# Tensor engine schedule of the opening loop: placing the x transposes and the modulation-column matmuls among the first GEMM group's products

A Trainium2 kernel in raw Bass, reviewed for correctness before it was run.

## The reference

~~~python
import jax, jax.numpy as jnp
from jax import lax
import numpy as np
D_MODEL = 2048
BATCH = 1
SEQ = 1024
DEPTH = 1
POOL_WINDOWS = (2, 4, 8, 16)
POOL_GROUPS = 4
POOL_GROUP_DIM = D_MODEL // 8
POOL_WIDTH = POOL_GROUPS * POOL_GROUP_DIM
MAX_POOL_WINDOW = 16
HEAD_DIM = 64
N_Q_HEADS = D_MODEL // 128
N_KV_HEADS = 4
Q_PER_KV = N_Q_HEADS // N_KV_HEADS
ATTN_WIDTH = N_Q_HEADS * HEAD_DIM
KV_WIDTH = N_KV_HEADS * HEAD_DIM
WINDOW = 128
BLOCK = 128
N_BRANCHES = 2
DEEPNORM_ALPHA = (2 * DEPTH) ** 0.25
DEEPNORM_BETA = (8 * DEPTH) ** -0.25
LN_EPS = 1e-5
OFF_PGATE = POOL_WIDTH
OFF_Q = 2 * POOL_WIDTH
OFF_K = OFF_Q + ATTN_WIDTH
OFF_V = OFF_K + KV_WIDTH
OFF_AGATE = OFF_V + KV_WIDTH
OFF_MERGE = OFF_AGATE + ATTN_WIDTH
N_IN = OFF_MERGE + N_BRANCHES * D_MODEL
kernel_name = "hybrid_pool_swa_sink_gated_deepnorm"
def _layernorm(x, g, b):
    xf = x.astype(jnp.float32)
    mu = jnp.mean(xf, axis=-1, keepdims=True)
    var = jnp.mean(jnp.square(xf - mu), axis=-1, keepdims=True)
    return ((xf - mu) * lax.rsqrt(var + LN_EPS) * g + b).astype(x.dtype)
def _pool_mixer(p, w_grp, scale):
    B, S, _ = p.shape
    cs = jnp.cumsum(p.astype(jnp.float32), axis=1)
    cs = jnp.pad(cs, ((0, 0), (MAX_POOL_WINDOW, 0), (0, 0)))
    pos = jnp.arange(S)
    pooled = []
    for g, w in enumerate(POOL_WINDOWS):
        lo, hi = g * POOL_GROUP_DIM, (g + 1) * POOL_GROUP_DIM
        win_sum = cs[:, MAX_POOL_WINDOW:, lo:hi] - cs[:, MAX_POOL_WINDOW - w:MAX_POOL_WINDOW - w + S, lo:hi]
        count = jnp.minimum(pos + 1, w).astype(jnp.float32)[None, :, None]
        pooled.append(win_sum / count)
    pooled = jnp.concatenate(pooled, axis=-1).astype(p.dtype) - p
    pooled = pooled.reshape(B, S, POOL_GROUPS, POOL_GROUP_DIM)
    mixed = jnp.einsum('bsgc,gcd->bsgd', pooled, w_grp).reshape(B, S, POOL_WIDTH)
    return mixed * scale
def _sliding_window_attention(q, k, v, sinks):
    B, S, _ = q.shape
    nb = S // BLOCK
    qb = q.reshape(B, nb, BLOCK, N_KV_HEADS, Q_PER_KV, HEAD_DIM)
    kb = k.reshape(B, nb, BLOCK, N_KV_HEADS, HEAD_DIM)
    vb = v.reshape(B, nb, BLOCK, N_KV_HEADS, HEAD_DIM)
    def with_prev(t):
        prev = jnp.pad(t[:, :-1], ((0, 0), (1, 0), (0, 0), (0, 0), (0, 0)))
        return jnp.concatenate([prev, t], axis=2)
    kw, vw = with_prev(kb), with_prev(vb)
    scores = jnp.einsum('bnqhgd,bnkhd->bnhgqk', qb, kw).astype(jnp.float32) * (HEAD_DIM ** -0.5)
    qi = jnp.arange(BLOCK)[:, None]
    kj = jnp.arange(2 * BLOCK)[None, :]
    rel = BLOCK + qi - kj
    band = (rel >= 0) & (rel < WINDOW)
    key_pos = jnp.arange(nb)[:, None] * BLOCK - BLOCK + kj
    valid = band[None] & (key_pos >= 0)[:, None, :]
    scores = jnp.where(valid[None, :, None, None], scores, -jnp.inf)
    sink = sinks.astype(jnp.float32).reshape(N_KV_HEADS, Q_PER_KV)[None, None, :, :, None, None]
    m = jnp.maximum(jnp.max(scores, axis=-1, keepdims=True), sink)
    e = jnp.exp(scores - m)
    probs = (e / (jnp.sum(e, axis=-1, keepdims=True) + jnp.exp(sink - m))).astype(v.dtype)
    o = jnp.einsum('bnhgqk,bnkhd->bnqhgd', probs, vw)
    return o.reshape(B, S, ATTN_WIDTH)
def _layer(x, c, w_ada, b_ada, w_in, w_pool_grp, pool_scale, sinks, w_pool_up, w_attn_up, w_out, ln_g, ln_b):
    mod = jax.nn.silu(c) @ w_ada + b_ada
    shift, scale, gate = jnp.split(mod, 3, axis=-1)
    u = x * (1 + scale[:, None, :]) + shift[:, None, :]
    h = u @ w_in
    p_in, p_gate, q, k, v, a_gate, g_merge = jnp.split(
        h, [OFF_PGATE, OFF_Q, OFF_K, OFF_V, OFF_AGATE, OFF_MERGE], axis=-1)
    y_pool = _pool_mixer(p_in, w_pool_grp, pool_scale) * jax.nn.silu(p_gate)
    y_attn = _sliding_window_attention(q, k, v, sinks) * jax.nn.silu(a_gate)
    g_pool, g_attn = jnp.split(jax.nn.sigmoid(g_merge), N_BRANCHES, axis=-1)
    merged = g_pool * (y_pool @ w_pool_up) + g_attn * (y_attn @ w_attn_up)
    out = merged @ w_out
    return _layernorm(DEEPNORM_ALPHA * x + gate[:, None, :] * out, ln_g, ln_b)
def setup_inputs(seed: int = 0) -> dict:
    key = jax.random.key(seed)
    ks = jax.random.split(key, 14)
    D = D_MODEL
    f32 = jnp.float32
    nrm = lambda k, shape, s: jax.random.normal(k, shape, f32) * s
    col_scale = jnp.ones((N_IN,), f32).at[OFF_V:OFF_AGATE].set(DEEPNORM_BETA)
    return {
        "x": nrm(ks[0], (BATCH, SEQ, D), 1.0),
        "c": nrm(ks[1], (BATCH, D), 1.0),
        "w_ada": nrm(ks[2], (DEPTH, D, 3 * D), D ** -0.5),
        "b_ada": nrm(ks[3], (DEPTH, 3 * D), 0.02),
        "w_in": nrm(ks[4], (DEPTH, D, N_IN), D ** -0.5) * col_scale,
        "w_pool_grp": nrm(ks[5], (DEPTH, POOL_GROUPS, POOL_GROUP_DIM, POOL_GROUP_DIM), POOL_GROUP_DIM ** -0.5),
        "pool_scale": 1.0 + nrm(ks[6], (DEPTH, POOL_WIDTH), 0.1),
        "sinks": nrm(ks[7], (DEPTH, N_Q_HEADS), 1.0),
        "w_pool_up": nrm(ks[8], (DEPTH, POOL_WIDTH, D), POOL_WIDTH ** -0.5 * DEEPNORM_BETA),
        "w_attn_up": nrm(ks[9], (DEPTH, ATTN_WIDTH, D), ATTN_WIDTH ** -0.5 * DEEPNORM_BETA),
        "w_out": nrm(ks[10], (DEPTH, D, D), D ** -0.5 * DEEPNORM_BETA),
        "ln_g": 1.0 + nrm(ks[11], (DEPTH, D), 0.05),
        "ln_b": nrm(ks[12], (DEPTH, D), 0.02),
    }
def reference(x, c, w_ada, b_ada, w_in, w_pool_grp, pool_scale, sinks, w_pool_up, w_attn_up, w_out, ln_g, ln_b):
    for l in range(DEPTH):
        x = _layer(x, c, w_ada[l], b_ada[l], w_in[l], w_pool_grp[l], pool_scale[l], sinks[l],
                   w_pool_up[l], w_attn_up[l], w_out[l], ln_g[l], ln_b[l])
    return x
_drawn_inputs = setup_inputs
def setup_inputs(seed=0):
    import zlib
    import numpy as np
    out = dict(_drawn_inputs(seed))
    spreads = {}
    factors = {'b_ada': 8.0, 'pool_scale': 6.125, 'sinks': 8.0, 'ln_b': 2.909}
    for name, (base, spread) in spreads.items():
        noise = np.random.default_rng([zlib.crc32(name.encode()), seed]).standard_normal(out[name].shape)
        drawn = base * np.exp(spread * noise) if base else spread * noise
        out[name] = __import__('jax').numpy.asarray(drawn.astype(out[name].dtype))
    for name, factor in factors.items():
        out[name] = (out[name] * factor).astype(out[name].dtype)
    return out
~~~

## The kernel before

This version passed the check below.

Parts that the change does not touch are left out, as marked.

~~~python
from contextlib import ExitStack
import concourse.bass as bass
from concourse import mybir
F32 = mybir.dt.float32
F32R = mybir.dt.float32r
ALU = mybir.AluOpType
ACT = mybir.ActivationFunctionType
AX = mybir.AxisListType
P = 128
D = 2048
S = 1024
NK = D // P
POOL_WINDOWS = (2, 4, 8, 16)
PAD = 16
PW = 1024
AW = 1024
KVW = 256
HD = 64
BLK = 128
NB = S // BLK
QG = 4
OFF_PGATE = PW
OFF_Q = 2 * PW
OFF_K = OFF_Q + AW
OFF_V = OFF_K + KVW
OFF_AGATE = OFF_V + KVW
OFF_MERGE = OFF_AGATE + AW
ALPHA = 2.0 ** 0.25
EPS = 1e-5
MASKED = -1e30
GC = 256
HS = S // 2
NPAIR = 8
RING = 4
G_V, G_PIN, G_SILU, G_Q, G_MERGE, G_UP, G_OUT = 1, 2, 6, 14, 18, 34, 42
READ_UP = 4 * G_MERGE
OC = 512
NOUT = 8
DIRECT = 6
LAG = 2
PASSES = ((0, 0), (0, 1), (1, 0))
def first_pair(g):
    return NPAIR * g + NPAIR
def first_out(og):
    return first_pair(G_OUT) + NK * og
def hybrid_layer(nc, x, c, w_ada, b_ada, w_in, w_pool_grp, pool_scale, sinks,
                 w_pool_up, w_attn_up, w_out, ln_g, ln_b, out):
    with ExitStack() as ctx:
        def sb(name, shape, dt=F32):
            return ctx.enter_context(nc.sbuf_tensor(name, shape, dt))
        def sem(name):
            return ctx.enter_context(nc.semaphore(name))
        def scratch(name, shape):
            return nc.dram_tensor(name, shape, F32, kind="Internal").ap()
        d_k = scratch("d_k", (KVW, S))
        d_v = scratch("d_v", (S, KVW))
        d_p = scratch("d_p", (PW, S))
        d_silu = scratch("d_silu", (PW + AW, S))
        d_q = scratch("d_q", (AW, S))
        d_tanh = scratch("d_tanh", (2 * D, S))
        d_y = scratch("d_y", (PW + AW, S))
        d_m = scratch("d_m", (D, S))
        d_gate = scratch("d_gate", (NK, P))
        with nc.sbuf_tensor("act_raw", [P, 2, NK, S], F32) as act_raw:
            pass
        act = sb("act", [P, 2, NK, S], F32R)
        wraw = sb("wraw", [P, RING, 2, GC])
        wsp = sb("wsp", [P, RING, 2, 2, GC], F32R)
        ident = sb("ident", [P, P])
        ones = sb("ones", [P, 1])
        mask = sb("mask", [P, 2 * BLK])
        csb = sb("csb", [P, 16])
        ctanh = sb("ctanh", [P, 16])
        bias_mod = sb("bias_mod", [P, NK, 2])
        bias_gate = sb("bias_gate", [P, NK])
        mod = sb("mod", [P, NK, 2])
        gcol = sb("gcol", [P, NK])
        pscale = sb("pscale", [P, 8])
        sink = sb("sink", [P, 16])
        corr = sb("corr", [P, 4, 16])
        small = sb("small", [P, 8, 4])
        stats = sb("stats", [P, 4, 4, 6])
        mv = sb("mv", [P, 4, 2])
        lnc = sb("lnc", [P, 8, 4])
        W1 = sb("W1", [P, 8256])
        with nc.sbuf_tensor("R2", [P, 5120], F32) as R2:
            pass
        with nc.sbuf_tensor("pooled", [P, 2, 2, S], F32R) as pooled, \
                nc.sbuf_tensor("wg", [P, 2, 2, 256], F32R) as wg:
            pass
        with nc.sbuf_tensor("qs", [P, 2, QG * BLK], F32R) as qs, \
                nc.sbuf_tensor("ks", [P, 2, 2 * BLK], F32R) as ks, \
                nc.sbuf_tensor("vz", [P, 2, 2, 2, P], F32R) as vz, \
                nc.sbuf_tensor("pt", [P, 2, 2, QG * BLK], F32R) as pt:
            pass
        ada_slots = [W1[:, 4096 * n:4096 * n + 4096].rearrange("p (s t d) -> p s t d", s=2, t=16) for n in range(2)] \
            + [act_raw[:, n, 12:16, :].rearrange("p k n -> p (k n)")
               .rearrange("p (s t d) -> p s t d", s=2, t=16) for n in range(2)]
        xb = R2[:, 0:2048].rearrange("p (b t d) -> p b t d", b=2, t=8)
        u32 = R2[:, 2048:3072]
        acc = R2[:, 3072:3584].rearrange("p (b s d) -> p b s d", b=2, s=2)
        rows = R2[:, 3584:3968].rearrange("p (a d) -> p a d", a=3)
        stage = W1[:, 0:2048].rearrange("p (b n) -> p b n", b=4)
        stage0 = R2[:, 3072:5120].rearrange("p (b n) -> p b n", b=4)
        tanhb = W1[:, 2048:4096].rearrange("p (b n) -> p b n", b=4)
        adag = W1[:, 4096:8192].rearrange("p (b t d) -> p b t d", b=2, t=16)
        PB = PAD + S
        praw = W1[:, 2048:2048 + 2 * PB].rearrange("p (c n) -> p c n", c=2)
        win = [W1[:, 2048 + (2 + n) * PB:2048 + (3 + n) * PB] for n in range(2)]
        psilu = W1[:, 2048 + 4 * PB:].rearrange("p (b n) -> p b n", b=4)
        wgraw = psilu[:, 0, :].rearrange("p (c n) -> p c n", c=2)
        qraw = W1[:, 2048:2560].rearrange("p (g n) -> p g n", g=QG)
        kraw = W1[:, 2560:2816]
        vraw = W1[:, 2816:3072].rearrange("p (h n) -> p h n", h=2)
        asilu = W1[:, 3072:3584].rearrange("p (g n) -> p g n", g=QG)
        yst = W1[:, 3584:4096].rearrange("p (g n) -> p g n", g=QG)
        prob = W1[:, 4096:6144].rearrange("p (h g n) -> p h g n", h=2, g=QG)
        tgate = [W1[:, 2048 * n:2048 * n + 2048].rearrange("p (t n) -> p t n", t=2) for n in range(2)]
        yraw = W1[:, 6144:8192].rearrange("p (b n) -> p b n", b=2)
        z = W1[:, 0:8192].rearrange("p (t n) -> p t n", t=4)
        gateb = R2[:, 0:2048]
        lateraw = R2[:, 2048:3072].rearrange("p (b n) -> p b n", b=2)
        g_all = R2[:, 3072:5120]
        b_all = wraw.rearrange("p s k n -> p (s k n)")
        lngb = R2[:, 3072:5120].rearrange("p (b s n) -> p b s n", b=2, s=2)
        mraw = R2[:, 3072:5120].rearrange("p (b n) -> p b n", b=2)
        ps = ctx.enter_context(nc.psum_tensor("ps", [P, 8, 512], F32))
        pool_steps = sem("pool_steps")
        dve_steps = sem("dve_steps")
        setup_in = sem("setup_in")
        consts = sem("consts")
        ones_made = sem("ones_made")
        cols_t = sem("cols_t")
        cols_c = sem("cols_c")
        c_tanh = sem("c_tanh")
        w_landed = [sem(f"w_landed{n}") for n in range(RING)]
        w_hi = sem("w_hi")
        w_lo = sem("w_lo")
        w_used = sem("w_used")
        x_landed = [sem(f"x_landed{n}") for n in range(2)]
        ada_landed = [[sem(f"ada_landed{n}_{s}") for s in range(2)] for n in range(4)]
        x_turned = sem("x_turned")
        ada_mult = sem("ada_mult")
        acc_made = sem("acc_made")
        mod_done = sem("mod_done")
        mod_made = sem("mod_made")
        u_made = sem("u_made")
        a_hi = sem("a_hi")
        a_lo = sem("a_lo")
        gemm_done = sem("gemm_done")
        dve_read = sem("dve_read")
        act_read = sem("act_read")
        tanh_made = sem("tanh_made")
        stored = [sem(f"stored{n}") for n in range(4)]
        agate_landed = [sem(f"agate_landed{n}") for n in range(2)]
        gmult = sem("gmult")
        gmod_done = sem("gmod_done")
        gcol_made = sem("gcol_made")
        grow_t = sem("grow_t")
        grow_c = sem("grow_c")
        grow_stored = sem("grow_stored")
        p_landed = sem("p_landed")
        wg_landed = sem("wg_landed")
        ps_landed = sem("ps_landed")
        chain = sem("chain")
        win_made = sem("win_made")
        pooled_hi = sem("pooled_hi")
        pooled_lo = sem("pooled_lo")
        wg_hi = sem("wg_hi")
        wg_lo = sem("wg_lo")
# ... lines 171 to 213 left out
        def wait(eng, s, value):
            if not isinstance(value, int) or value > 0:
                eng.wait_ge(s, value)
        ada_v = w_ada[0].rearrange("(t p) n -> p t n", p=P)
# ... lines 218 to 220 left out
        IN, PUP, AUP, OUT = range(4)
# ... lines 222 to 228 left out
        def _(sp):
# ... lines 230 to 238 left out
            def load_ada(k):
                before = ada_before(k)
                for s, off in ((0, D), (1, 0)):
                    if before is not None:
                        sp.wait_ge(mod_done, 2 * before + s + 1)
                    sp.dma_start(ada_slots[ada_slot[k]][:, s], ada_v[:, :, off + k * P:off + (k + 1) * P]).then_inc(
# ... lines 245 to 296 left out
        def _(pool):
# ... lines 298 to 346 left out
            def load_qkv(n, p, it):
                wait(pool, qkv_lo, it)
                first = isinstance(n, int) and n == 0
                for par in range(2):
                    src = d_q[(2 * p + par) * QG * HD:(2 * p + par + 1) * QG * HD, bass.ds(n * BLK, BLK)]
# ... lines 352 to 381 left out
            def merge_group(n, p, it, after):
                if after is not None:
                    load_qkv(*after)
                store_yatt(n, p, it)
                if after is not None:
                    load_asilu(*after)
                store_banks(d_tanh, it * GC, act_read, it * 4)
            merge_group(0, 0, 0, (0, 1, 1))
            merge_group(0, 1, 1, (1, 0, 2))
            with pool.Fori(1, NB - 1) as n:
                merge_group(n, 0, 2 * n, (n, 1, 2 * n + 1))
                merge_group(n, 1, 2 * n + 1, (n + 1, 0, 2 * n + 2))
            merge_group(NB - 1, 0, 2 * NB - 2, (NB - 1, 1, 2 * NB - 1))
            def load_fill(f, src, raw):
                wait(pool, a_lo, f - 1)
                start(raw[:, f % 2], src[(f % NK) * P:(f % NK + 1) * P, :]).then_inc(fill_landed[f % 2], 16)
            pool.wait_ge(ypool_stored, 16 * 16)
            for f in range(NK, NK + 8):
                load_fill(f, d_y, yraw)
            merge_group(NB - 1, 1, 2 * NB - 1, None)
            for b in range(4):
                pool.wait_ge(stored[b], 16 * G_UP)
            pool.wait_ge(yatt_stored, 16 * 2 * 2 * NB)
            load_fill(NK + 8, d_y, yraw)
            load_fill(NK + 9, d_y, yraw)
            for which in range(2):
                start(tgate[which], d_tanh[which * D:which * D + GC, :].rearrange("(t p) n -> p t n", p=P)
                      ).then_inc(tg_landed[which], 16)
            for f in range(NK + 10, 2 * NK):
                load_fill(f, d_y, yraw)
            def up_stores(i, load_next):
                for t in range(2):
                    pool.wait_ge(m_made, i * 4 + 2 * t + 2)
                    start(d_m[bass.ds(i * GC + t * P, P), :], tgate[1][:, t]).then_inc(m_stored, 16)
                if load_next:
                    start(tgate[0], d_tanh[bass.ds(i * GC + GC, GC), :].rearrange("(t p) n -> p t n", p=P)
                                   ).then_inc(tg_landed[0], 16)
                    pool.wait_ge(m_stored, i * 32 + 32)
                    start(tgate[1], d_tanh[bass.ds(i * GC + (D + GC), GC), :]
                                   .rearrange("(t p) n -> p t n", p=P)).then_inc(tg_landed[1], 16)
            with pool.Fori(0, 7) as i:
                up_stores(i, True)
            pool.wait_ge(grow_stored, 16)
            start(gateb, d_gate.rearrange("t p -> (t p)").partition_broadcast(P)
                           ).then_inc(gateb_landed, 16)
            def store_out(cc):
                pool.wait_ge(zb_made, (cc + 1) * 4)
                cols = slice(cc * OC, (cc + 1) * OC)
                start(out_v[:, 0:4, cols], z[:, :, cols]).then_inc(out_stored[cc], 16)
                pool.wait_ge(out_stored[cc], 16)
                start(z[:, :, cols], x_v[:, 4:8, cols]).then_inc(x_in_z[cc], 16)
            pool.wait_ge(m_stored, 7 * 32)
            for f in range(2 * NK, 2 * NK + 10):
                load_fill(f, d_m, mraw)
            up_stores(7, False)
            pool.wait_ge(m_stored, 8 * 32)
            for f in range(2 * NK + 10, 3 * NK):
                load_fill(f, d_m, mraw)
            for c in range(4):
                start(z[:, :, c * OC:(c + 1) * OC], x_v[:, 0:4, c * OC:(c + 1) * OC]).then_inc(x_in_z[c], 16)
            pool.wait_ge(a_lo, 3 * NK)
            for cc in range(4):
                wait(pool, zb_made, (cc - 1) * 4)
                for s, src in ((0, ln_g), (1, ln_b)):
                    start(lngb[:, cc % 2, s], src[0, cc * OC:(cc + 1) * OC].partition_broadcast(P)
                          ).then_inc(lngb_landed[cc % 2], 16)
                if cc:
                    store_out(cc - 1)
            store_out(3)
            start(g_all, ln_g[0].partition_broadcast(P)).then_inc(gb_all_landed, 16)
            pool.wait_ge(w_lo, first_out(NOUT - 1))
            start(b_all, ln_b[0].partition_broadcast(P)).then_inc(gb_all_landed, 16)
            for t in range(4):
                parts = 4 if t == 3 else 2
                for n in range(parts):
                    w = D // parts
                    pool.wait_ge(zb_made, 16 + 4 * t + (n + 1) * 4 // parts)
                    start(out_v[:, 4 + t, n * w:(n + 1) * w], z[:, t, n * w:(n + 1) * w]).then_inc(tail_stored, 16)
        @block.tensor
        def _(pe):
            def product(dst, stat, mov, first, last, done=None, start=None, between=None):
                for n, (a, b) in enumerate(PASSES):
                    mm = nc.tensor.matmul(dst, stat(a), mov(b), start=first and n == 0, stop=last and n == 2)
                    if n == 0 and start is not None:
                        mm.then_inc(start, 1)
                    if n == 2 and done is not None:
                        mm.then_inc(done, 1)
                    if between is not None:
                        between()
            def begin_pair(g, j):
                pe.wait_ge(w_lo, first_pair(g) + (j + 1))
            def group_rows(g, reuse, nk=NK, j0=0, kt0=0, bank0=0, hooks=None, fill0=None):
                for k in range(nk):
                    j = j0 + k // 2
                    if k % 2 == 0:
                        begin_pair(g, j)
                    if hooks and k in hooks:
                        hooks[k]()
                    if fill0 is not None:
                        pe.wait_ge(a_lo, fill0 + kt0 + k + 1)
                    for b in range(4):
                        t, h = b // 2, b % 2
                        if k == 0:
                            reuse(b)
                        product(ps[:, bank0 + b, :],
                                lambda a: wsp[:, j % RING, a, k % 2, t * P:(t + 1) * P],
                                lambda a: act[:, a, kt0 + k, h * HS:(h + 1) * HS],
                                k == 0, k == nk - 1,
                                done=gemm_done if k == nk - 1 else None,
                                start=w_used if k % 2 == 0 and b == 0 else None)
            pe.wait_ge(consts, 5)
            pe.wait_ge(setup_in, 64)
            nc.tensor.transpose(ps[:, 7, 0:16], rows[0:16, 0, :], ident[0:16, 0:16])
            nc.tensor.transpose(ps[:, 7, 64:112], rows[0:48, 1, :], ident[0:48, 0:48])
            nc.tensor.transpose(ps[:, 7, 128:136], rows[0:8, 2, :], ident[0:8, 0:8]).then_inc(cols_t, 1)
            def turn_x(k, h):
                for t in range(4):
                    mm = nc.tensor.transpose(ps[:, 4 + h, t * P:(t + 1) * P], xb[:, k % 2, 4 * h + t, :], ident[:])
                return mm
            def v_step(k, t0, bank0, first_start, middle=None):
                for t in range(4):
                    for n, (a, b) in enumerate(PASSES):
                        slot = first_start[1]
                        mm = nc.tensor.matmul(ps[:, bank0 + t // 2, (t % 2) * GC:(t % 2 + 1) * GC],
                                              act[:, a, k, (t0 + t) * P:(t0 + t + 1) * P],
                                              wsp[:, slot, b, k % 2, :], start=k == 0 and n == 0 and t % 2 == 0,
                                              stop=k == NK - 1 and n == 2, skip_group_check=True)
                        if n == 0 and t == 0 and first_start[0]:
                            mm.then_inc(w_used, 1)
                    if k == NK - 1 and t % 2 == 1:
                        mm.then_inc(gemm_done, 1)
                    if t == 1 and middle is not None:
                        middle()
            for k in range(NK + LAG):
                def direct(s, t):
                    if t == 0:
                        pe.wait_ge(ada_landed[ada_slot[k]][s], 16 * ada_uses(k))
                    nc.tensor.matmul(ps[:, 5, s:s + 1], ada_slots[ada_slot[k]][:, s, t, :], csb[:, t:t + 1],
                                     start=s == 0 and t == 0, stop=False, skip_group_check=True)
                def mod_columns():
                    for s in range(2):
                        pe.wait_ge(acc_made, 2 * k + s + 1)
                        if k == 0:
                            pe.wait_ge(ones_made, 1)
                        nc.tensor.matmul(ps[:, 5, s:s + 1], acc[:, k % 2, s, :], ones[:], start=False, stop=True,
                                         skip_group_check=True).then_inc(mod_done, 1)
                def turn_rest():
                    pe.wait_ge(mod_made, k + 1)
                    turn_x(k, 1).then_inc(x_turned, 1)
                columns = []
                if k < NK:
                    pe.wait_ge(x_landed[k % 2], 16 * (k // 2 + 1))
                    wait(pe, u_made, k)
                    turn_x(k, 0)
                    if k == 0:
                        pe.wait_ge(cols_c, 6)
                    columns = [(s, t) for s in range(2) for t in range(DIRECT)]
                def between():
                    for st in columns[:2]:
                        direct(*st)
                    del columns[:2]
                if k >= LAG:
                    kt = k - LAG
                    j = kt // 2
                    if kt % 2 == 0:
                        pe.wait_ge(w_lo, 2 * j + 1)
                    pe.wait_ge(a_lo, kt + 1)
                    for b in range(4):
                        t, h = b // 2, b % 2
                        product(ps[:, b, :],
                                lambda a: wsp[:, 2 * j % RING, a, kt % 2, t * P:(t + 1) * P],
                                lambda a: act[:, a, kt, h * HS:(h + 1) * HS],
                                kt == 0, kt == NK - 1, done=gemm_done if kt == NK - 1 else None,
                                start=w_used if kt and kt % 2 == 0 and b == 0 else None, between=between)
                        if k < NK and b == 3:
                            mod_columns()
                    if kt % 2 == 0:
                        pe.wait_ge(w_lo, 2 * j + 2)
                    v_step(kt, 0, 6, (kt % 2 == 1, (2 * j + 1) % RING), middle=turn_rest if k < NK else None)
                else:
                    while columns:
                        between()
                    mod_columns()
                    turn_rest()
            for k in range(NK):
                if k % 2 == 0:
                    begin_pair(G_V, k // 2)
                v_step(k, 4, 4, (k % 2 == 0, (k // 2) % RING))
            def after_dve(g):
                return lambda b: pe.wait_ge(dve_read, g * 4 + (b - 3))
            with pe.Fori(0, 4) as i:
                group_rows(i + G_PIN, after_dve(i + G_PIN))
            with pe.Fori(0, 8) as i:
                def gate_chunk(m):
                    def go():
                        pe.wait_ge(acc_made, 2 * i + (2 * NK + m + 1))
                        nc.tensor.matmul(ps[:, 6, m:m + 1], acc[:, m, 0, :], ones[:], start=True, stop=True
                                         ).then_inc(gmod_done, 1)
                    return go
                group_rows(i + G_SILU, after_dve(i + G_SILU), hooks={9: gate_chunk(0)})
                gate_chunk(1)()
            pe.wait_ge(gcol_made, 17)
            nc.tensor.transpose(ps[0:16, 7, 0:P], gcol[:], ident[:]).then_inc(grow_t, 1)
            with pe.Fori(0, 4) as i:
                def mixer():
                    pe.wait_ge(wg_lo, i + 1)
                    pe.wait_ge(pooled_lo, 2 * i + 2)
                    for b in range(4):
                        t, h = b // 2, b % 2
                        for kc in range(2):
                            product(ps[:, 4 + b, :],
                                    lambda a: wg[:, a, kc, t * P:(t + 1) * P],
                                    lambda a: pooled[:, a, kc, h * HS:(h + 1) * HS],
                                    kc == 0, kc == 1, done=mix_done if kc else None)
                group_rows(i + G_Q, after_dve(i + G_Q), hooks={12: mixer})
            def merge_group(n, p, it, reuse):
                first = isinstance(n, int) and n == 0
                halves = (1,) if first else (0, 1)
                keys = slice(BLK, 2 * BLK) if first else slice(0, 2 * BLK)
                def tidx(par, hf):
                    return 2 * it + par if first else 4 * it - 4 + (2 * par + hf)
                def scores(par):
                    def go():
                        if par == 0:
                            pe.wait_ge(qkv_lo, it + 1)
                        wait(pe, max_made, 2 * it + par)
                        rows_ = slice(par * HD, (par + 1) * HD)
                        for g in range(QG):
                            off = (g % 2) * 2 * BLK
                            product(ps[:, 4 + g // 2, off + keys.start:off + keys.stop],
                                    lambda a: qs[rows_, a, g * BLK:(g + 1) * BLK],
                                    lambda a: ks[rows_, a, keys], True, True,
                                    done=qk_done if g == QG - 1 else None)
                    return go
                def turn(par, hf):
                    def go():
                        pe.wait_ge(prob_made, 2 * it + par + 1)
                        wait(pe, pt_lo, tidx(par, hf))
                        for g in range(QG):
                            mm = nc.tensor.transpose(ps[:, 6, g * BLK:(g + 1) * BLK],
                                                     prob[:, par, g, hf * BLK:(hf + 1) * BLK], ident[:])
                        mm.then_inc(turned, 1)
                    return go
                def pv(par):
                    def go():
                        if par == 0:
                            wait(pe, yatt_made, it)
                        for hf in halves:
                            pe.wait_ge(pt_lo, tidx(par, hf) + 1)
                            product(ps[:, 7, :], lambda a: vz[:, a, par, hf, :], lambda a: pt[:, hf, a, :],
                                    par == 0 and hf == halves[0], par == 1 and hf == 1, done=pv_done)
                    return go
                def both(*f):
                    return lambda: [g() for g in f]
                hooks = {2: scores(0), 5: scores(1), 10: turn(0, 1), 14: turn(1, 1)}
                if first:
                    hooks |= {12: pv(0)}
                else:
                    hooks |= {8: turn(0, 0), 12: both(turn(1, 0), pv(0))}
                group_rows(it + G_MERGE, reuse, hooks=hooks)
                pv(1)()
            def after_act(it):
                return lambda b: pe.wait_ge(act_read, it * 4 + (b - 3))
            pe.wait_ge(mix_read, 16)
            merge_group(0, 0, 0, after_dve(G_MERGE))
            merge_group(0, 1, 1, after_act(1))
            with pe.Fori(1, NB) as n:
                merge_group(n, 0, 2 * n, after_act(2 * n))
                merge_group(n, 1, 2 * n + 1, after_act(2 * n + 1))
            def up_group(i, reuse_a, reuse_b, fill):
                group_rows(i + G_UP, reuse_a, nk=8, fill0=fill)
                group_rows(i + G_UP, reuse_b, nk=8, j0=4, kt0=8, bank0=4, fill0=fill)
            up_group(0, lambda b: pe.wait_ge(act_read, 61 + b), lambda b: pe.wait_ge(yatt_made, 2 * NB), NK)
            with pe.Fori(1, 8) as i:
                up_group(i, lambda b: pe.wait_ge(dve_read, i * 8 + (READ_UP - 8 + b + 1)),
                         lambda b: pe.wait_ge(dve_read, i * 8 + (READ_UP - 4 + b + 1)), None)
            def out_group(og, h, st):
                for k in range(NK):
                    pe.wait_ge(w_lo, first_out(og) + (k + 1))
                    if h == 0:
                        pe.wait_ge(a_lo, 2 * NK + k + 1)
                    for t in range(4):
                        if k == 0:
                            pe.wait_ge(dve_read, og * 4 + (READ_UP + 57 + t))
                        product(ps[:, 4 * st + t, :],
                                lambda a: act[:, a, k, h * HS + t * P:h * HS + (t + 1) * P],
                                lambda a: wsp[:, k % RING, a].rearrange("p k n -> p (k n)"),
                                k == 0, k == NK - 1, done=gemm_done if k == NK - 1 else None,
                                start=w_used if t == 0 else None)
            with pe.Fori(0, 2) as i:
                out_group(2 * i, 0, 0)
                out_group(2 * i + 1, 0, 1)
            for c in range(3):
                out_group(4 + c, 1, c % 2)
            for t in range(4):
                pe.wait_ge(dve_read, (NOUT - 1) * 4 + (READ_UP + 57 + t))
                for k in range(NK):
                    if t == 0:
                        pe.wait_ge(late_lo, k + 1)
                    product(ps[:, 4 + t, :],
                            lambda a: act[:, a, k, HS + t * P:HS + (t + 1) * P],
                            lambda a: act[:, a, k, 0:HS],
                            k == 0, k == NK - 1, done=gemm_done if k == NK - 1 else None)
        @block.scalar
        def _(act_e):
            def hi_pair(q0, i):
                s = i % RING
                act_e.wait_ge(w_landed[s], q0 * (16 // RING) + 16 * (i // RING + 1))
                wait(act_e, w_used, q0 + (i - RING + 1))
                nc.scalar.copy(wsp[:, s, 0].rearrange("p k n -> p (k n)"),
                               wraw[:, s].rearrange("p k n -> p (k n)")).then_inc(w_hi, 1)
            def group(g, hooks=None):
                for i in range(NPAIR):
                    hi_pair(first_pair(g), i + 3)
                    if hooks and i in hooks:
                        hooks[i]()
            def out_group(og, hooks=None, last=False):
                for i in range(NK):
                    if not last or i + 3 < NK:
                        hi_pair(first_out(og), i + 3)
                    if hooks and i in hooks:
                        hooks[i]()
            act_e.wait_ge(cols_t, 1)
            nc.scalar.activation(ctanh[:], ps[:, 7, 0:16], ACT.Tanh, scale=0.5).then_inc(c_tanh, 1)
            act_e.wait_ge(cols_c, 6)
            for k in range(NK + 1):
                def ada_products(s):
                    if k < NK:
                        act_e.wait_ge(ada_landed[ada_slot[k]][s], 16 * ada_uses(k))
                        for t in range(DIRECT, 16):
                            w = ada_slots[ada_slot[k]][:, s, t, :]
                            ins = nc.scalar.activation(w, w, ACT.Identity, scale=csb[:, t:t + 1])
# ... lines 714 to 752 left out
            def merge_group(n, p, it, extra={}):
                first = isinstance(n, int) and n == 0
                hfs = slice(1, 2) if first else slice(0, 2)
                keys = slice(BLK, 2 * BLK) if first else slice(0, 2 * BLK)
                def tidx(par, hf):
                    return 2 * it + par if first else 4 * it - 4 + (2 * par + hf)
                def split_qkv():
                    act_e.wait_ge(q_landed, it * 64 + 64)
                    if not first or it:
                        act_e.wait_ge(pv_done, 2 * it if first else 4 * it - 4)
                    nc.scalar.copy(qs[:, 0], qraw.rearrange("p g n -> p (g n)"))
# ... lines 764 to 776 left out
                def pt_split(par, hf):
                    if first and hf == 0:
                        return
                    act_e.wait_ge(turned, tidx(par, hf) + 1)
# ... lines 781 to 836 left out
        def _(dve):
# ... lines 838 to 847 left out
            def group(g, hooks=None):
                for i in range(NPAIR):
                    lo_pair(first_pair(g), i + 3)
                    if hooks and i in hooks:
                        hooks[i]()
            def out_group(og, hooks=None, last=False):
                for i in range(NK):
                    if not last or i + 3 < NK:
                        lo_pair(first_out(og), i + 3)
                    if hooks and i in hooks:
                        hooks[i]()
            nc.vector.memset(ones[:], 1.0).then_inc(ones_made, 1)
            dve.wait_ge(c_tanh, 1)
            nc.vector.scalar_tensor_tensor(csb[:], ctanh[:], 1.0, ps[:, 7, 0:16], ALU.add, ALU.mult).then_inc(cols_c, 1)
            dve.wait_ge(cols_c, 1)
            nc.vector.tensor_scalar(csb[:], csb[:], 0.5, None, ALU.mult).then_inc(cols_c, 1)
            nc.vector.tensor_scalar(bias_mod[:, :, 0], ps[:, 7, 80:96], 1.0, None, ALU.add).then_inc(cols_c, 1)
            nc.vector.tensor_copy(bias_mod[:, :, 1], ps[:, 7, 64:80]).then_inc(cols_c, 1)
            nc.vector.tensor_copy(bias_gate[:], ps[:, 7, 96:112]).then_inc(cols_c, 1)
            nc.vector.tensor_scalar(pscale[:], ps[:, 7, 128:136], 0.5, None, ALU.mult).then_inc(cols_c, 1)
            dve.wait_ge(cols_c, 6)
            dve.wait_ge(consts, 21)
            link(nc.vector.reciprocal(corr[:], corr[:]))
            for g, w in enumerate(POOL_WINDOWS):
                nc.vector.tensor_scalar(corr[:, g], corr[:, g], float(w), 1.0, ALU.mult, ALU.max)
            for k in range(NK + 1):
                def ada_sum(s):
                    if k < NK:
                        dve.wait_ge(ada_mult, 2 * k + s + 1)
                        nc.vector.tensor_reduce(acc[:, k % 2, s, :],
                                                ada_slots[ada_slot[k]][:, s, DIRECT:, :].rearrange("p t d -> p d t"),
                                                AX.X, ALU.add).then_inc(acc_made, 1)
                ada_sum(0)
# ... lines 881 to 970 left out
            def merge_group(n, p, it, extra={}):
                first = isinstance(n, int) and n == 0
                hfs = slice(1, 2) if first else slice(0, 2)
                keys = slice(BLK, 2 * BLK) if first else slice(0, 2 * BLK)
# ... lines 975 to 1014 left out
                def pt_split(par, hf):
                    if first and hf == 0:
                        return
                    dve.wait_ge(pt_hi, tidx(par, hf) + 1)
# ... lines 1019 to 1053 left out
            def up_group(i, hooks):
                inner = hooks.get(4)
                group(i + G_UP, hooks | {4: lambda: (gated(i, 0), inner and inner())})
                gated(i, 1)
                dve.wait_ge(dve_read, i * 8 + (READ_UP + 8))
# ... lines 1059 to 1148 left out
_INS = ["x", "c", "w_ada", "b_ada", "w_in", "w_pool_grp", "pool_scale", "sinks", "w_pool_up", "w_attn_up",
        "w_out", "ln_g", "ln_b"]
_OUT = ((1, S, D), "float32")
def kernel(**inputs):
# ... lines 1153 to 1158 left out
    for name in _INS:
        a = _np.ascontiguousarray(inputs[name])
        arrays[f"in_{name}_dram"] = a
        args.append(nc.dram_tensor(f"in_{name}_dram", a.shape, _mybir.dt.from_np(a.dtype), kind="ExternalInput").ap())
    args.append(nc.dram_tensor("out_0_dram", _OUT[0], _mybir.dt.from_np(_np.dtype(_OUT[1])), kind="ExternalOutput").ap())
# ... lines 1164 to 1167 left out
~~~

## The change

The opening loop on the tensor engine overlaps three jobs: transposing x, building the shift and scale columns from `w_ada`, and running the first GEMM group and half of the V group two steps behind. The change moves the first half of the x transposes from the head of a step to just after the first bank's product, so the engine can begin multiplying without waiting for x or for the previous u. The twelve direct `w_ada` matmuls are spread evenly, one after each of the twelve product passes instead of two after each of the first six. `TURN_AT` and `REST_AT` name the two insertion points so that they can be tuned.

~~~diff
--- before.py
+++ after.py
@@ -36,8 +36,10 @@
 READ_UP = 4 * G_MERGE
 OC = 512
 NOUT = 8
 DIRECT = 6
+TURN_AT = 0
+REST_AT = 1
 LAG = 2
 PASSES = ((0, 0), (0, 1), (1, 0))
 def first_pair(g):
     return NPAIR * g + NPAIR
@@ -509,9 +511,9 @@
                         if n == 0 and t == 0 and first_start[0]:
                             mm.then_inc(w_used, 1)
                     if k == NK - 1 and t % 2 == 1:
                         mm.then_inc(gemm_done, 1)
-                    if t == 1 and middle is not None:
+                    if t == REST_AT and middle is not None:
                         middle()
             for k in range(NK + LAG):
                 def direct(s, t):
                     if t == 0:
@@ -529,18 +531,18 @@
                     pe.wait_ge(mod_made, k + 1)
                     turn_x(k, 1).then_inc(x_turned, 1)
                 columns = []
                 if k < NK:
+                    if k == 0:
+                        pe.wait_ge(cols_c, 6)
+                    columns = [(s, t) for s in range(2) for t in range(DIRECT)]
+                def turn_first():
                     pe.wait_ge(x_landed[k % 2], 16 * (k // 2 + 1))
                     wait(pe, u_made, k)
                     turn_x(k, 0)
-                    if k == 0:
-                        pe.wait_ge(cols_c, 6)
-                    columns = [(s, t) for s in range(2) for t in range(DIRECT)]
                 def between():
-                    for st in columns[:2]:
-                        direct(*st)
-                    del columns[:2]
+                    if columns:
+                        direct(*columns.pop(0))
                 if k >= LAG:
                     kt = k - LAG
                     j = kt // 2
                     if kt % 2 == 0:
@@ -552,14 +554,17 @@
                                 lambda a: wsp[:, 2 * j % RING, a, kt % 2, t * P:(t + 1) * P],
                                 lambda a: act[:, a, kt, h * HS:(h + 1) * HS],
                                 kt == 0, kt == NK - 1, done=gemm_done if kt == NK - 1 else None,
                                 start=w_used if kt and kt % 2 == 0 and b == 0 else None, between=between)
+                        if k < NK and b == TURN_AT:
+                            turn_first()
                         if k < NK and b == 3:
                             mod_columns()
                     if kt % 2 == 0:
                         pe.wait_ge(w_lo, 2 * j + 2)
                     v_step(kt, 0, 6, (kt % 2 == 1, (2 * j + 1) % RING), middle=turn_rest if k < NK else None)
                 else:
+                    turn_first()
                     while columns:
                         between()
                     mod_columns()
                     turn_rest()
~~~

## The check

The check is the build for the chip, then a run in the instruction-level simulator with its race detector on. The run must end, and the outputs must be finite and agree with the reference within bounds. The ways it can end:

A. it passes
B. a data race: two accesses to the same memory (SBUF, PSUM or DRAM) that nothing orders, a PSUM bank conflict among them
C. a semaphore race: a wait that different increments can meet, or an increment or clear that is not ordered with a wait and can change what the wait sees
D. deadlock or hang: instructions wait on each other for ever, whether the build finds the cycle, the simulator stops, or the run times out
E. NaN or inf turns up in an output or on the way
F. wrong values: finite, but they differ from the reference by more than the check allows
G. a read of memory that was never written or still holds another tile's data, or an access out of bounds
H. the build refuses the kernel: no space, an operand or instruction that the hardware rules do not allow, or a check of the builder such as low-precision accumulation
I. the chip stops the program with an error

## The review, before the run

**Bank 5 of `ps`: the main risk.** Bank 5 has two uses in each step.
- `direct` and `mod_columns` accumulate the two modulation columns in `ps[:, 5, s:s + 1]`.
- After `mod_made`, `turn_x(k, 1)` writes the second half of the transposed x over the whole of `ps[:, 5, 0:512]`. The u computation then reads banks 4 and 5 and increments `u_made`.

The next step's first column matmul, `direct(0, 0)` with `start=True`, therefore overwrites column 0 of data that u(k-1) reads.

Before the change, `wait(pe, u_made, k)` stood at the head of step k, ahead of every `direct`. It protected bank 4 for `turn_x(k, 0)` and also bank 5 for the columns. Now that wait sits in `turn_first()`, called after the product of `b == TURN_AT`, which is 0. `product` calls `between()` after each of its three passes, so `direct(0,0)`, `direct(0,1)` and `direct(0,2)` are all issued before the `u_made` wait in every step from k = 2 to 15.

**Does another wait order them?** These are the tensor engine's waits between `turn_x(k-1, 1).then_inc(x_turned, 1)` and `direct(0,0)` of step k.
- `pe.wait_ge(a_lo, kt + 1)` with kt = k-2 asks for a_lo >= k-1, which covers fills 0 to k-2. u(k-1) feeds fill k-1. `u32` is a single 1024-wide buffer, so low part k-2 comes before u(k-1) overwrites it. The wait does not imply u(k-1).
- `pe.wait_ge(w_lo, 2 * j + 1)` occurs only for even kt. For odd kt the last w_lo wait is in step k-1 before `v_step`, hence before x_turned reaches k. u(k-1) cannot have run by then.
- From k = 4 on, `ada_landed` follows a load gated by `mod_done` of an earlier slot user, which is this engine's own progress. It is a prefetch and should not depend on u(k-1).
- The remaining `v_step` blocks and the pass-0 matmul contain no wait.

For k = 3: x_turned reaches 3 inside step 2. Six 256-column matmuls follow, then step 3 waits a_lo >= 2, issues one 512-column matmul, and `direct(0,0)` writes `ps[:, 5, 0:1]`. u(2) may still be queued or reading bank 5, and `u_made >= 3` is awaited only two directs later. If the write wins, position 512 of that u tile is lost. The Trainium skill's PSUM page says that different engines touching one bank and quadrant at once collide, even on different columns.

At k = 0 and 1 the order is safe: `turn_first()` runs before `between()` in the `else` branch.

**Checked and found safe.**
- Column count: 12 columns, and 4 banks × 3 passes gives 12 `between()` calls, so the list is empty before `mod_columns()`.
- Accumulation in bank 5: only `direct(0,0)` has start. Column 1 finds its bits clear and overwrites. `turn_first` writes bank 4, so it does not disturb the open columns.
- Bank 4: `turn_x(k, 0)` still follows `u_made >= k`.
- `mod_made`: `turn_rest` still waits for k+1 before covering the columns.
- `xb`: `x_landed` still precedes both halves' reads, since `turn_first` precedes `turn_rest`.
- `cols_c`: the wait precedes the first use of `csb`, and its producers depend on `cols_t`, not on x, so there is no cycle.
- `REST_AT` = 1 equals the old literal.
- Steps 16 and 17: `columns` is empty and `turn_first` is skipped. a_lo >= 16 in step 17 covers u(15) before the V group reuses banks 4 and 5.
- Semaphore increments keep their number and order. Shapes and dtypes do not change.

The place that deserves least trust is `between()` in the b = 0 product, ahead of `turn_first()`. The race detector should report the bank 5 write against u's read before any output is compared.

A 6%, B 86%, C 1%, D 1%, E 1%, F 3%, G 1%, H 0.5%, I 0.5%.

Forecast: B.

## The result

The version failed with a data race.

~~~text
PsumBankConflict: PSUM bank conflict (core 0): DVE READ(ps) and the earlier PE WRITE(ps) both use PSUM bank 5, partitions 0-31, and nothing orders them: the earlier instruction is PE instruction #99 and engine DVE is only synchronized with PE instructions through #87. Two engines may not access one 2048-byte PSUM bank within the same 32-partition quadrant at the same time, reads included and whether or not their bytes overlap (here partitions 0-127 on PE and 0-127 on DVE): the bank is one single-ported RAM per partition and the hardware does not arbitrate. On trn2 the NEFF runs to completion and NRT reports TRAINIUM_NC_ERROR_TYPE_PSUM_COLLISION (NRT_EXEC_COMPLETED_WITH_ERR, code 1004), a colliding read can return corrupted data and a colliding Activation or DVE write is mostly dropped; measured for every pairing of a PE write, an Activation read or write and a DVE read or write in one block, clean across quadrants and across banks. Order the two with a semaphore wait, or put them on different banks. (neuron-cc's scheduler fences such pairs, in a pass concourse does not run; Tile serializes the accesses to each PSUM bank.)
Prior Instruction I-1935 :  PE Matmult out=[dt.float32@ps_set+2560:[[4096, 128], [1, 1]]] in=[dt.float32@csb_set+2:[[16, 128], [1, 1]], dt.float32@act_raw_set+28928:[[32768, 128], [1, 128]]] start_tensor_calc=False stop_tensor_calc=False tile_size=(128, 128) tile_position=(0, 0) 
Current Instruction I-8550 : DVE TensorScalarPtr out=[dt.float32@R2_set+2560:[[5120, 128], [1, 512]]] in=[dt.float32@ps_set+2560:[[4096, 128], [1, 512]], dt.float32@mod_set+4:[[32, 128], [1, 1]], dt.float32@mod_set+5:[[32, 128], [1, 1]]] op0=AluOpType.mult reverse0=False op1=AluOpType.add reverse1=False apply_transpose=False is_tensor_scalar_addr=False is_scalar_tensor_tensor=False is_tensor_tensor_scan=False negate_second_output=False  update:S[u_made]++1
~~~

## The repair

A later version passed the same check. Against the failing version:

~~~diff
--- before.py
+++ after.py
@@ -30,20 +30,19 @@
 MASKED = -1e30
 GC = 256
 HS = S // 2
 NPAIR = 8
 RING = 4
 G_V, G_PIN, G_SILU, G_Q, G_MERGE, G_UP, G_OUT = 1, 2, 6, 14, 18, 34, 42
 READ_UP = 4 * G_MERGE
 OC = 512
 NOUT = 8
-DIRECT = 6
-TURN_AT = 0
+DIRECT = 5
 REST_AT = 1
 LAG = 2
 PASSES = ((0, 0), (0, 1), (1, 0))
 def first_pair(g):
     return NPAIR * g + NPAIR
 def first_out(og):
     return first_pair(G_OUT) + NK * og
 def hybrid_layer(nc, x, c, w_ada, b_ada, w_in, w_pool_grp, pool_scale, sinks,
                  w_pool_up, w_attn_up, w_out, ln_g, ln_b, out):
@@ -494,32 +493,32 @@
             pe.wait_ge(consts, 5)
             pe.wait_ge(setup_in, 64)
             nc.tensor.transpose(ps[:, 7, 0:16], rows[0:16, 0, :], ident[0:16, 0:16])
             nc.tensor.transpose(ps[:, 7, 64:112], rows[0:48, 1, :], ident[0:48, 0:48])
             nc.tensor.transpose(ps[:, 7, 128:136], rows[0:8, 2, :], ident[0:8, 0:8]).then_inc(cols_t, 1)
             def turn_x(k, h):
                 for t in range(4):
                     mm = nc.tensor.transpose(ps[:, 4 + h, t * P:(t + 1) * P], xb[:, k % 2, 4 * h + t, :], ident[:])
                 return mm
-            def v_step(k, t0, bank0, first_start, middle=None):
+            def v_step(k, t0, bank0, first_start, after=None):
                 for t in range(4):
                     for n, (a, b) in enumerate(PASSES):
                         slot = first_start[1]
                         mm = nc.tensor.matmul(ps[:, bank0 + t // 2, (t % 2) * GC:(t % 2 + 1) * GC],
                                               act[:, a, k, (t0 + t) * P:(t0 + t + 1) * P],
                                               wsp[:, slot, b, k % 2, :], start=k == 0 and n == 0 and t % 2 == 0,
                                               stop=k == NK - 1 and n == 2, skip_group_check=True)
                         if n == 0 and t == 0 and first_start[0]:
                             mm.then_inc(w_used, 1)
                     if k == NK - 1 and t % 2 == 1:
                         mm.then_inc(gemm_done, 1)
-                    if t == REST_AT and middle is not None:
-                        middle()
+                    if after is not None:
+                        after(t)
             for k in range(NK + LAG):
                 def direct(s, t):
                     if t == 0:
                         pe.wait_ge(ada_landed[ada_slot[k]][s], 16 * ada_uses(k))
                     nc.tensor.matmul(ps[:, 5, s:s + 1], ada_slots[ada_slot[k]][:, s, t, :], csb[:, t:t + 1],
                                      start=s == 0 and t == 0, stop=False, skip_group_check=True)
                 def mod_columns():
                     for s in range(2):
                         pe.wait_ge(acc_made, 2 * k + s + 1)
@@ -536,38 +535,43 @@
                         pe.wait_ge(cols_c, 6)
                     columns = [(s, t) for s in range(2) for t in range(DIRECT)]
                 def turn_first():
                     pe.wait_ge(x_landed[k % 2], 16 * (k // 2 + 1))
                     wait(pe, u_made, k)
                     turn_x(k, 0)
                 def between():
                     if columns:
                         direct(*columns.pop(0))
+                def after_v(t):
+                    if t == 0:
+                        while columns:
+                            between()
+                        mod_columns()
+                    if t == REST_AT:
+                        turn_rest()
                 if k >= LAG:
                     kt = k - LAG
                     j = kt // 2
                     if kt % 2 == 0:
                         pe.wait_ge(w_lo, 2 * j + 1)
                     pe.wait_ge(a_lo, kt + 1)
                     for b in range(4):
                         t, h = b // 2, b % 2
                         product(ps[:, b, :],
                                 lambda a: wsp[:, 2 * j % RING, a, kt % 2, t * P:(t + 1) * P],
                                 lambda a: act[:, a, kt, h * HS:(h + 1) * HS],
                                 kt == 0, kt == NK - 1, done=gemm_done if kt == NK - 1 else None,
-                                start=w_used if kt and kt % 2 == 0 and b == 0 else None, between=between)
-                        if k < NK and b == TURN_AT:
+                                start=w_used if kt and kt % 2 == 0 and b == 0 else None, between=between if b else None)
+                        if k < NK and b == 0:
                             turn_first()
-                        if k < NK and b == 3:
-                            mod_columns()
                     if kt % 2 == 0:
                         pe.wait_ge(w_lo, 2 * j + 2)
-                    v_step(kt, 0, 6, (kt % 2 == 1, (2 * j + 1) % RING), middle=turn_rest if k < NK else None)
+                    v_step(kt, 0, 6, (kt % 2 == 1, (2 * j + 1) % RING), after=after_v if k < NK else None)
                 else:
                     turn_first()
                     while columns:
                         between()
                     mod_columns()
                     turn_rest()
             for k in range(NK):
                 if k % 2 == 0:
                     begin_pair(G_V, k // 2)
~~~

## Which parts matter

Each of these was run through the same check:

- only the part of the repair at lines 545 to 545 (from `if k >= LAG:`) of the failing version: failed with a data race, as before
- the repair without its part at lines 39 to 40 (from `DIRECT = 6`) of the failing version: passed the check

## Why

The fault is the order of two things in a step of the opening loop. The column matmuls start before the wait that frees their bank. The change moved `wait(pe, u_made, k)` from the head of the step into `turn_first()`, which runs after the whole product of `b == TURN_AT`, that is b = 0. `product` calls `between()` after each of its three passes, and `between()` now issues `direct(*columns.pop(0))`. In a step with LAG <= k < NK, three column matmuls therefore go out ahead of the wait.

All of them write `ps[:, 5, s:s + 1]`. In the step before, `turn_x(k, 1)` filled all of bank 5 with transposed x, and the vector engine turns that into u. The vector engine's increment of `u_made` tells the tensor engine that this read is over.

The message can be placed by its operands. The vector instruction reads `ps` from element 2560 (5 × 512), 512 wide, with `mod` elements 4 and 5. That is the second half of u for k = 2. The matmul writes one column at element 2560 and takes `csb` column 2. Its weights begin at `act_raw` 28928, which is 28672 (slot n = 1, tile 12) plus 256. So it is `direct(0, 2)`.

Counting tensor-engine matmuls and transposes from 1, without waits, gives the trip.
- The set-up issues 3, and steps 0 and 1 issue 22 each, which makes 47.
- Step 2 issues 10 for b = 0 with `turn_first`, 18 for the other banks, 2 in `mod_columns` and 6 V matmuls. That makes 83.
- The four transposes of `turn_rest` are #84 to #87, and #87 carries `x_turned`.
- Six more V matmuls are #88 to #93.
- In step 3, the products are #94, #96 and #98, and `direct(0,0)`, `direct(0,1)` and `direct(0,2)` are #95, #97 and #99.

Both printed numbers fit: the vector engine is "only synchronized with PE instructions through #87", and the conflicting write is #99. Step 3 begins with `a_lo` >= 2, which covers fills 0 and 1 only. There is no `w_lo` wait there because kt = 1 is odd.

The line of the repair that removes the fault is `between=between if b else None`. No column matmul is issued in the b = 0 product, so the first one follows `turn_first()` and its `u_made` wait on the same engine. The vector instruction that reads bank 5 is the one that updates `u_made`, so this is a true ordering, not a silenced check.

`after_v` is needed with that line to keep the sums whole. Three banks give nine calls of `between()`, while there are twelve columns (ten with `DIRECT = 5`). Its loop `while columns:` issues the rest before `mod_columns()`. Had `mod_columns()` stayed at b = 3, the left-over columns would miss the sum. That variant was not run.

The runs of parts agree. The part at line 545, which only adds the definition of `after_v`, failed as before, since nothing called it. The repair without `DIRECT = 5` and the removal of `TURN_AT` passed, so that part has nothing to do with the race. Renaming `middle` to `after` is only wiring.

A smaller cure would put `wait(pe, u_made, k)` ahead of the b loop, for k < NK only since x is turned in NK steps, and leave the transposes where they are. This was not run.

The evidence does not settle whether even steps race as well, because the vector engine's code that orders `w_lo` against u is left out. Nor does it show what values the failing version would have produced.

## On a chip

Yes, it would do harm if the accesses overlap: the Trainium skill's PSUM page says that two engines on one bank and quadrant at once raise `PSUM_COLLISION`, and that colliding reads mostly return wrong data. Even without overlap, the code shows `direct(0, 0)` with `start` overwriting column 0 of the bank, so a write that lands before the read replaces one value of transposed x in each partition. How often the timing on a chip would bring this about is not shown.

## The review in hindsight

The review named the failure, the bank and the step. What decided it was listing every tensor-engine wait between `turn_x(k-1, 1).then_inc(x_turned, 1)` and the first column matmul, and finding, for odd kt, that none implies u(k-1). Its worked case, k = 3 with `a_lo` >= 2, is the trip that the message's instruction numbers count out to. It also saw that the same column is overwritten, so the fault is more than a bank conflict.

One part of the argument was left open. It said the directs are issued before the `u_made` wait "in every step from k = 2 to 15", but for even kt it noted only that a `w_lo` wait exists, without showing whether this wait leaves u(k-1) open. The first report came in step 3, not step 2, so for even steps a race stays unproven.

## What to carry to other kernels

When a wait is moved later together with the work it visibly guards, list every other instruction that used to stand behind it and look for a second buffer that it protected. Here a wait that went along with the bank 4 transposes also guarded the bank 5 columns, and in step 3 no other wait did. Look inside callbacks too: a hook called after each pass issues its work before anything placed after the whole product. In PSUM, count the whole bank and quadrant as shared between engines, even when the matmul writes a single column.
